# A change to a kernel

A Trainium2 kernel in raw Bass. Each change is traced through the code before it is run; then its result is given, and at the end why.

## The inputs

From the reference program:

~~~python
D_MODEL = 1024
BATCH = 1
SEQ = 512
DEPTH = 2
GRID_W = 64
CTX_LEN = 256
HEAD_DIM = 64
A_HEADS = D_MODEL // 128
A_KV_HEADS = A_HEADS // 4
A_GROUP = A_HEADS // A_KV_HEADS
B_HEADS = D_MODEL // 256
B_VDIM = 2 * HEAD_DIM
A_WIDTH = A_HEADS * HEAD_DIM
B_WIDTH = B_HEADS * B_VDIM
D_MIX = A_WIDTH + B_WIDTH
A_Q = A_HEADS * HEAD_DIM
A_KV = A_KV_HEADS * HEAD_DIM
B_QK = B_HEADS * 2 * HEAD_DIM
B_V = B_HEADS * B_VDIM
COL_SIZES = (A_Q, A_KV, A_KV, B_QK, B_QK, B_V)
D_IN = sum(COL_SIZES)
D_FF = ((8 * D_MODEL // 3 + 127) // 128) * 128
CONV_W = 3
Q_BLOCK = 128
ROPE_THETA = 10000.0
EPS = 1e-6
kernel_name = "hybrid_gqa_diffattn_convffn_dit"
_drawn_inputs = setup_inputs
def setup_inputs(seed: int = 0) -> dict:
    key = jax.random.key(seed)
    ks = jax.random.split(key, 24)
    f32 = jnp.float32
    nrm = lambda k, shape, s: jax.random.normal(k, shape, f32) * s
    return {
        "x": nrm(ks[0], (BATCH, SEQ, D_MODEL), 1.0),
        "c": nrm(ks[1], (BATCH, D_MODEL), 1.0),
        "ctx": nrm(ks[2], (BATCH, CTX_LEN, D_MODEL), 1.0),
        "c_ctx": nrm(ks[3], (D_MODEL,), 1.0),
        "w_ada": nrm(ks[4], (DEPTH, D_MODEL, 6 * D_MODEL), 0.3 * D_MODEL ** -0.5),
        "b_ada": nrm(ks[5], (DEPTH, 6 * D_MODEL), 0.02),
        "g_attn": 1.0 + nrm(ks[6], (DEPTH, D_MODEL), 0.02),
        "w_in": nrm(ks[7], (DEPTH, D_MODEL, D_IN), D_MODEL ** -0.5),
        "g_qa": 1.0 + nrm(ks[8], (DEPTH, HEAD_DIM), 0.02),
        "g_ka": 1.0 + nrm(ks[9], (DEPTH, HEAD_DIM), 0.02),
        "lam_q1": nrm(ks[10], (DEPTH, HEAD_DIM), 0.1),
        "lam_k1": nrm(ks[11], (DEPTH, HEAD_DIM), 0.1),
        "lam_q2": nrm(ks[12], (DEPTH, HEAD_DIM), 0.1),
        "lam_k2": nrm(ks[13], (DEPTH, HEAD_DIM), 0.1),
        "g_sub": 1.0 + nrm(ks[14], (DEPTH, B_VDIM), 0.02),
        "w_o": nrm(ks[15], (DEPTH, D_MIX, D_MODEL), D_MIX ** -0.5),
        "g_ffn": 1.0 + nrm(ks[16], (DEPTH, D_MODEL), 0.02),
        "w_up": nrm(ks[17], (DEPTH, D_MODEL, 2 * D_FF), D_MODEL ** -0.5),
        "conv_w": nrm(ks[18], (DEPTH, CONV_W, 2 * D_FF), CONV_W ** -0.5),
        "conv_b": nrm(ks[19], (DEPTH, 2 * D_FF), 0.02),
        "w_down": nrm(ks[20], (DEPTH, D_FF, D_MODEL), D_FF ** -0.5),
        "g_final": 1.0 + nrm(ks[21], (D_MODEL,), 0.02),
    }
def setup_inputs(seed=0):
    import zlib
    import numpy as np
    out = dict(_drawn_inputs(seed))
    spreads = {}
    factors = {'g_attn': 8.0,
     'g_qa': 8.0,
     'g_ka': 8.0,
     'lam_q1': 8.0,
     'lam_k1': 8.0,
     'lam_q2': 4.483,
     'lam_k2': 3.747,
     'g_sub': 8.0,
     'g_ffn': 8.0,
     'conv_b': 8.0,
     'g_final': 2.742}
    for name, (base, spread) in spreads.items():
        noise = np.random.default_rng([zlib.crc32(name.encode()), seed]).standard_normal(out[name].shape)
        drawn = base * np.exp(spread * noise) if base else spread * noise
        out[name] = __import__('jax').numpy.asarray(drawn.astype(out[name].dtype))
    for name, factor in factors.items():
        out[name] = (out[name] * factor).astype(out[name].dtype)
    return out
~~~

## The kernel

This version passes the check below. Parts that the changes do not touch are left out, as marked.

~~~python
import math
from contextlib import ExitStack
import concourse.bass as bass
from concourse import mybir
D = 1024
DEPTH = 2
SEQ, CTX = 512, 256
TOK = SEQ + CTX
GRID_W = 64
P = 128
HD = 64
KT = D // P
# ... lines 13 to 24 left out
RAW, RING = 2, 4
# ... lines 26 to 50 left out
def in_unit(l, p, c):
    return unit0(l) + (2 * p + c) * IN_UNITS
# ... lines 53 to 60 left out
    after = [[] for _ in range(IN_UNITS + 1)]
    if prev and prev["p"] == 0:
        xs = [(prev, x) for x in prev["tiles"]]
        after[2], after[3] = xs[:1], xs[1:3]
        if ch["p"] == 1:
            older = prev["prev"]
            after[0] = [(older, x) for x in older["tiles"][3:]]
# ... lines 68 to 70 left out
            after[u] = [(prev, x) for x in prev["tiles"][2 * u - 2:2 * u]]
# ... lines 72 to 80 left out
def chunk_plan():
    plan = []
    for l in range(DEPTH):
        last = l == DEPTH - 1
        for p in range(3):
            for c in range(2):
                ch = dict(l=l, p=p, c=c, q=len(plan), unit=in_unit(l, p, c), tiles=[])
                for t in range(TOK // P):
                    full = not (last and t >= SEQ // P)
                    if p == 0:
                        maps = [(0, 2, "k", 8), (4, 2, "q", 0)] if c == 0 else [(0, 6, "q", 2)]
                        v = (2, 2) if c == 0 else None
                    else:
                        maps = [(0, 4, "k", 4), (4, 2, "q", 0)] if c == 0 else [(0, 2, "q", 2)]
                        v = (2, 4) if c == 1 else None
                    cols = (0, CHUNK)
                    if not full:
                        maps = [m for m in maps if m[2] == "k"]
# ... lines 99 to 104 left out
                    ch["tiles"].append(dict(t=t, maps=maps, v=v, cols=cols))
# ... lines 106 to 110 left out
        for x in ch["tiles"]:
# ... lines 112 to 131 left out
def attention_plan(chunks):
    phases = []
    sid = tid = item_id = 0
    buf_user = {}
    for l in range(DEPTH):
        for p in range(3):
# ... lines 138 to 166 left out
            order = []
            tiles = chunks[6 * l + 5]["tiles"] if p == 2 else []
            first = items[0]["S"]
# ... lines 170 to 174 left out
            for i, it in enumerate(items):
# ... lines 176 to 185 left out
                rest = [("S", s) for x in items[n_front:upto] for s in x["S"]]
                n_front = max(n_front, min(upto, len(items)))
                per_t = -(-len(rest) // LEADS)
                for kind, x in back:
                    if kind == "T":
                        order += rest[:per_t]
                        rest = rest[per_t:]
                    order.append((kind, x))
                order += rest
            phases.append(dict(l=l, p=p, items=items, order=order))
    return phases
def backbone(nc, x_in, cc_in, small_in, lam_in, ada_in, w_in, out, x_spill):
# ... lines 198 to 202 left out
    phases = attention_plan(chunks)
    def chunk_of(l, p, c):
        return chunks[6 * l + 2 * p + c]
    def phase_of(l, p):
        return phases[3 * l + p]
    base = -(-nc.sbuf_base // 64) * 64
    KB = 1024
    R_X = base
    R_H = R_X + 35 * KB
    R_QKV = R_H + 48 * KB
    R_O = R_QKV + 48 * KB
    R_W = R_O + 24 * KB
    R_TAB = R_W + 40 * KB
    R_SMALL = R_TAB + 4 * KB
    at = [R_SMALL]
    def place(name, shape, dt, offset):
        return nc.alloc_sbuf_tensor_at(name, shape, dt, offset=offset)
# ... lines 220 to 226 left out
    x_sb = place("x_sb", [P, KT, TOK], f32, R_X)
    p_sb = place("p_sb", [P, PROBS, TOK], f32, R_X)
    ptmp = place("ptmp", [P, TOK], f32, R_X + 24 * KB)
    pt_at = [R_X + 27 * KB, R_X + 31 * KB, R_TAB]
    pt_hi = [place(f"pt_hi{i}", [P, SEQ], f32r, pt_at[i]) for i in range(TURNS)]
    pt_lo = [place(f"pt_lo{i}", [P, SEQ], f32r, pt_at[i] + 2 * KB) for i in range(TURNS)]
    raw = place("raw", [P, 6, CHUNK], f32, R_X)
    raw_01 = place("raw_01", [P, 6, CHUNK], f32, R_O)
    raw_10 = place("raw_10", [P, 6, CHUNK], f32, R_O + 12 * KB)
    raw_20 = place("raw_20", [P, 4, CHUNK], f32, R_O + 18 * KB)
    raw_20c = place("raw_20c", [P, 2, CHUNK], f32, R_TAB)
    rawsq = place("rawsq", [P, 6, CHUNK], f32, R_X + 9 * KB)
    split = place("split", [P, 2, 10, 2, HD], f32, R_X + 18 * KB)
    rope1 = place("rope1", [P, 6, HD], f32, R_X + 28 * KB)
    rope2 = place("rope2", [P, 6, HD], f32, R_X + 28 * KB + 1536)
    roped = place("roped", [P, 2, 6, HD], f32, R_X + 31 * KB)
    c_bc = place("c_bc", [P, 2, D], f32, R_X + 24 * KB)
    sqsum = place("sqsum", [P, TOK], f32, R_X + 32 * KB)
    h_hi = place("h_hi", [P, KT, TOK], f32r, R_H)
    h_lo = place("h_lo", [P, KT, TOK], f32r, R_H + 24 * KB)
    y_sb = place("y_sb", [P, KT, SEQ], f32, R_H)
    osq = place("osq", [P, 2, TOK], f32, R_H)
    dgo = place("dgo", [P, 4, P], f32, R_H + 6 * KB)
    qk = place("qk", [P, 12, TOK], f32r, R_QKV)
    v_hi = place("v_hi", [P, 6, 256], f32r, R_QKV + 36 * KB)
    v_lo = place("v_lo", [P, 6, 256], f32r, R_QKV + 42 * KB)
    oh = place("oh", [P, KT, TOK], f32r, R_QKV)
    ol = place("ol", [P, KT, TOK], f32r, R_QKV + 24 * KB)
    a_hi = place("a_hi", [P, 8, TOK], f32r, R_QKV)
    a_lo = place("a_lo", [P, 8, TOK], f32r, R_QKV + 24 * KB)
    o_sb = place("o_sb", [P, KT, TOK], f32, R_O)
    conv_g = place("conv_g", [P, TOK], f32, R_O)
    conv_v = place("conv_v", [P, TOK], f32, R_O + 3 * KB)
    sqt = place("sqt", [P, 2, TOK], f32, R_O)
    ht = place("ht", [P, 2, TOK], f32, R_O + 6 * KB)
    ada_first = place("ada_first", [P, FIRST_ADA, D], f32, R_H)
# ... lines 263 to 268 stand in the diff
    lamv = place("lamv", [P, DEPTH, 4, HD], f32, R_O)
    w_raw = place("w_raw", [P, RAW, UNIT], f32, R_W)
    w_hi = place("w_hi", [P, RING, UNIT], f32r, R_W + 8 * KB)
    w_lo = place("w_lo", [P, RING, UNIT], f32r, R_W + 24 * KB)
    tabs = place("tabs", [P, 4, 4, HD], f32, R_TAB)
    sm = small("sm", [P, S_END])
# ... lines 275 to 282 left out
    nlam = small("nlam", [P, DEPTH])
# ... lines 284 to 288 left out
    rs = small("rs", [P, 8])
    ri = small("ri", [P, 8])
    rl = small("rl", [P, 8])
    n_sd = small("n_sd", [P, 24])
    n_r = small("n_r", [P, 24])
    assert at[0] <= nc.sbuf_usable_end, (at[0], nc.sbuf_usable_end)
    raw_21 = place("raw_21", [P, 6, CHUNK], f32, R_H)
    split_21 = place("split_21", [P, 2, 10, 2, HD], f32, R_H + 24 * KB)
    rope1_21 = place("rope1_21", [P, 6, HD], f32, R_H + 34 * KB)
    rope2_21 = place("rope2_21", [P, 6, HD], f32, R_H + 34 * KB + 1536)
    roped_21 = place("roped_21", [P, 2, 6, HD], f32, R_H + 37 * KB)
# ... lines 300 to 307 stand in the diff
        if (ch["p"], ch["c"]) == (1, 0):
            return raw_10[:, t, :]
        if (ch["p"], ch["c"]) == (2, 0):
            return raw_20[:, t, :] if t < 4 else raw_20c[:, t - 4, :]
        if (ch["p"], ch["c"]) == (2, 1):
            return raw_21[:, t, :]
# ... lines 314 to 317 left out
    with ctx:
        ps = ctx.enter_context(nc.psum_tensor("ps", [P, 8, 512], f32))
# ... lines 320 to 324 left out
        c_ready = sem("c_ready")
        ada_loaded = [sem("ada_loaded0"), sem("ada_loaded1")]
        first_ada_loaded = [sem(f"first_ada_loaded{i}") for i in range(FIRST_ADA // ADA_GROUP)]
        ada_used = sem("ada_used")
# ... lines 329 to 339 left out
        split_lo_done = sem("split_lo_done")
# ... lines 341 to 346 left out
        exp_done = sem("exp_done")
        recip_done = sem("recip_done")
        scaled_done = sem("scaled_done")
        probs_done = sem("probs_done")
# ... lines 351 to 400 left out
        def wait_unit(e, c, i=0):
            l, r = divmod(c, LAYER_UNITS)
            done_in = l * 6 + min(r, 6 * IN_UNITS) // IN_UNITS
            if r < 6 * IN_UNITS and r % IN_UNITS == IN_UNITS - 1:
                e.wait_ge(acc_done, chunks[l * 6 + r // IN_UNITS]["tiles"][-1]["acc"] + 1)
# ... lines 406 to 413 left out
        def norm_counts(j):
            tiles = sum(n_tiles(g) for g in norms[:j])
            hs = sum(len(g) * KT for g in norms[:j])
            return tiles, hs
# ... lines 418 to 420 left out
        def stat_tiles(s):
            kind, j = s
            return 4 * n_tiles(token_groups(j)) if kind == "sub" else n_tiles(norms[j])
        def stat_index(s):
            return stat_order.index(s)
        def stat_base(s):
# ... lines 427 to 432 stand in the diff
            def load_unit(c, i=0, first=False):
                if not first:
                    sp.wait_ge(w_lo_done, 4 * i + (c - RAW + 1))
                n = unit_width(c)
                sp.dma_start(w_raw[:, c % RAW, 0:n], w_in[4 * i + c, :, 0:n]).then_inc(w_loaded[c % RAW], 16)
# ... lines 438 to 445 stand in the diff
            def units(a, b):
                for c, d in unit_runs(a, b):
                    with sp.Fori(0, (d - c) // RING) as i:
                        for j in range(RING):
                            load_unit(c + j, i)
            load_c()
            sp.dma_start(sm[:, :], small_in).then_inc(small_loaded, 16)
            sp.dma_start(lamv[:, :, :, :].rearrange("p l a k -> p (l a k)"), lam_in).then_inc(small_loaded, 16)
            for g in range(FIRST_ADA // ADA_GROUP):
                a = slice(g * ADA_GROUP, (g + 1) * ADA_GROUP)
                sp.dma_start(ada_first[:, a, :], ada_in[a, :, :].rearrange("a p k -> p a k")) \
                    .then_inc(first_ada_loaded[g], 16)
            sp.dma_start(x_sb[:, :, :], x_in).then_inc(x_loaded, 16)
            for n in range(RING):
                load_unit(n, first=n < RAW)
            a = FIRST_ADA
            for j in range(2):
                load_ada(a + j, first=True)
            for j in range(RING):
                load_unit(RING + j)
# ... lines 466 to 482 stand in the diff
            def load_mid(g):
                b = slice(g * ADA_GROUP, (g + 1) * ADA_GROUP)
                a = slice(MID_ADA + g * ADA_GROUP, MID_ADA + (g + 1) * ADA_GROUP)
                sp.dma_start(ada_first[:, b, :], ada_in[a, :, :].rearrange("a p k -> p a k")) \
                    .then_inc(first_ada_loaded[g], 16)
            for g in range((MID_END - MID_ADA) // ADA_GROUP):
                load_mid(g)
                if g:
                    load_unit(wo_unit(0) + RING + g - 1)
            for d in range(g, KT):
                load_unit(wo_unit(0) + RING + d)
            a = 5 * KT
            for part, n in enumerate(PARTS):
                u = up_unit(0, part) + RING
                with sp.Fori(0, n // 2) as i:
                    for j in (0, 2):
                        for unit in (u + j, u + j + 1):
                            load_unit(unit, i)
                        for tile in (a + j, a + j + 1):
                            load_ada(tile, i)
# ... lines 503 to 506 left out
                else:
                    for j in range(KT):
                        load_unit(u + j)
                        if part == 0 or j % 2 == 0:
                            load_ada(a)
# ... lines 512 to 515 left out
        def _(pool):
# ... lines 517 to 528 left out
            done = RING
            for l in range(DEPTH):
                for at_step, (what, p, *c) in enumerate(LAYER_STEPS):
                    if what == "project":
                        if LAYER_STEPS[at_step + 1][0] == "attend":
                            upto = in_unit(l, p, c[0]) + IN_UNITS + RING
                            units(done, upto)
# ... lines 536 to 569 stand in the diff
                for k, (bank, col) in enumerate(pieces):
                    g = stat_base(s) + cols + k
                    dg = dgo if s[0] == "sub" else dgn
                    pe.wait_ge(diag_done, g + 1)
                    nc.tensor.matmul(ps[:, bank, col:col + P], ones, dg[:, (cols + k) % 4, :],
                                     start=True, stop=True).then_inc(spread_done, 1)
            def norm_stats(j):
# ... lines 577 to 583 left out
            def three(out, lhs, rhs, first, last):
                (lh, ll), (rh, rl_) = lhs, rhs
                nc.tensor.matmul(out, lh, rh, start=first, stop=False)
                nc.tensor.matmul(out, lh, rl_, start=False, stop=False)
                return nc.tensor.matmul(out, ll, rh, start=False, stop=last)
            def turn_tile(ch, x, last_item=None):
# ... lines 590 to 592 left out
                pe.wait_ge(split_lo_done, x["his"])
# ... lines 594 to 605 left out
            def project(l, p, c):
                ch = chunk_of(l, p, c)
# ... lines 608 to 610 left out
                for u in range(IN_UNITS):
# ... lines 612 to 616 left out
                    for x in ch["tiles"]:
                        t = x["t"]
                        if u == 0:
                            if last_item is not None:
                                if t == 0:
                                    pe.wait_ge(exp_done, last_item["S"][-1]["sid"] + 1)
                                elif t == 4:
                                    pe.wait_ge(pt_lo_done, last_item["T"][-1]["tid"] + 1)
                            elif prev:
                                pe.wait_ge(acc_copied, [y["acc"] for y in prev["tiles"] if y["t"] <= t][-1] + 1)
                        c0, c1 = x["cols"]
                        for kk in range(UNIT_K):
                            k = UNIT_K * u + kk
                            tok = slice(t * P, (t + 1) * P)
                            col = slice(kk * CHUNK + c0, kk * CHUNK + c1)
# ... lines 632 to 641 left out
            def attend(l, p):
                ph = phase_of(l, p)
                a, b = chunk_of(l, p, 0), chunk_of(l, p, 1)
                stored = [x["groups"][-1][0] + 1 for x in a["tiles"] + b["tiles"] if "tile" in x]
                stored_a = [x["groups"][-1][0] + 1 for x in a["tiles"] if "tile" in x]
                v_all = [x["vn"] + 1 for ch in (a, b) for x in ch["tiles"] if x["v"]][-1]
                pe.wait_ge(qk_stored, stored_a[-1])
                left = b if p == 2 else chunk_of(l, p + 1, 0)
                pe.wait_ge(acc_copied, left["tiles"][-1]["acc"] + 1)
                complete = False
                for kind, s in ph["order"]:
# ... lines 653 to 661 left out
                    if kind == "S":
                        sid, m = s["sid"], s["m"]
# ... lines 664 to 667 left out
                        if sid >= 2:
                            pe.wait_ge(exp_done, sid - 1)
                        lhs = qk[:, qs, s["q"] * P:(s["q"] + 1) * P]
                        k0 = it["k0"]
                        while k0 < it["k1"]:
                            k1 = min(k0 + 512, it["k1"])
                            at0 = k0 - it["k0"]
                            dst = ps[:, 2 * (sid % 2) + at0 // 512, 0:k1 - k0]
# ... lines 676 to 765 left out
            for l in range(DEPTH):
# ... lines 767 to 772 left out
                first = wo_unit(l)
# ... lines 774 to 797 left out
        def _(act):
            A = nc.scalar.activation
            step = Steps(act, act_step)
# ... lines 801 to 815 left out
            def norm_hi(j):
# ... lines 817 to 820 left out
                stats_sd(("norm", j), n_tiles(groups), D, j)
# ... lines 822 to 829 left out
            def square_x(d, j, groups, i=0):
                T = groups[-1][1]
                n = KT * j + d
                if not (isinstance(i, int) and n < 2):
                    act.wait_ge(sqsum_done, 4 * i + (n - 1))
                A(sqt[:, d % 2, 0:T], x_sb[:, 4 * i + d, 0:T], ACT.Square).then_inc(sq_done, 1)
            def tile_hi(ch, x):
                if x["v"]:
                    s0, n = x["v"]
                    act.wait_ge(acc_copied, x["acc"] + 1)
                    if n == 2:
                        src = raw_of(ch, x["t"])[:, s0 * HD:(s0 + 2) * HD].rearrange("p (k d) -> p k d", k=2) \
                            .unsqueeze(2).broadcast_to([P, 2, 2, HD])
                        dst = v_hi[:, x["t"], :].rearrange("p (k a d) -> p k a d", k=2, a=2)
                    else:
                        src = raw_of(ch, x["t"])[:, s0 * HD:(s0 + n) * HD]
                        dst = v_hi[:, x["t"], :]
                    A(dst, src, ACT.Copy).then_inc(v_hi_done, 1)
# ... lines 848 to 855 left out
                for s0, n, kind, _ in x["maps"]:
# ... lines 857 to 860 left out
                    else:
                        dst = split[:, i, b:b + 2 * n:2, :, :].bitcast(f32r)
                        ins = A(dst, u.unsqueeze(2).broadcast_to([P, n, 2, HD]), ACT.Copy)
# ... lines 864 to 869 left out
                      ps[:, 6 + g % 2, 0:m * P].rearrange("p (m t) -> p m t", m=m), ACT.Copy).then_inc(qk_stored, 1)
            tiles = [x for ch in chunks for x in ch["tiles"] if "tile" in x]
            for n, x in enumerate(tiles):
                if n >= 2:
                    x["prev2"] = tiles[n - 2]["groups"][-1][0] + 1
            def chunk_copies(ch):
# ... lines 876 to 881 stand in the diff
                    A(raw_of(ch, x["t"])[:, c0:c1], ps[:, x["t"], c0:c1], ACT.Copy).then_inc(acc_copied, 1)
                if p == 0:
                    full = [x for x in ch["tiles"] if x["cols"][1] == CHUNK]
                    act.wait_ge(acc_copied, ch["tiles"][-1]["acc"] + 1)
                    n = len(full)
                    buf = raw_01 if c else raw
                    ins = A(rawsq[:, 0:n, :], buf[:, 0:n, :], ACT.Square)
                    if n < len(ch["tiles"]):
                        ins = A(rawsq[:, n:, 0:256], buf[:, n:6, 0:256], ACT.Square)
                    ins.then_inc(raw_squared, 1)
            def head_sd_step(ch):
                if ch["p"] == 0:
                    k = 2 * ch["l"] + ch["c"]
                    act.wait_ge(head_ss_done, k + 1)
                    n = 36 if len(ch["tiles"]) == 6 else 24
# ... lines 897 to 903 left out
            def store_last(xs):
                for _, x in xs[-1:]:
                    tile_store(x)
            def project(l, p, c):
                ch = chunk_of(l, p, c)
                prev = ch["prev"]
# ... lines 910 to 916 stand in the diff
                    turn_tiles(xs)
                    if u == IN_UNITS - 1:
                        store_last(xs)
                        chunk_copies(ch)
                        unit_hi(n + RING)
                    else:
# ... lines 923 to 928 left out
            def attend(l, p):
                waiting = []
                def exponentials(s):
                    it, sid, m = s["item"], s["sid"], s["m"]
                    k = it["k1"] - it["k0"]
                    act.wait_ge(bias_done, sid + 1)
                    if m == 0:
                        dst = p_sb[:, it["slots"][s["qi"]], 0:k]
# ... lines 937 to 939 left out
                    else:
                        dst = ptmp[:, 0:k]
                        if comb_no[sid] > 1:
                            act.wait_ge(probs_done, comb_no[sid] - 1)
                    src = ps[:, 2 * (sid % 2):2 * (sid % 2) + 2, :].rearrange("p a b -> p (a b)")[:, 0:k]
                    A(dst, src, ACT.Exp, bias=nb[:, sid % 8:sid % 8 + 1],
                      accum_out=rs[:, sid % 8:sid % 8 + 1]).then_inc(exp_done, 1)
                for kind, s in phase_of(l, p)["order"]:
                    if kind == "split":
                        while waiting:
                            exponentials(waiting.pop(0))
                        tile_hi(chunk_of(l, p, 1), s)
# ... lines 952 to 955 left out
                    it = s["item"]
                    if kind == "S":
# ... lines 958 to 960 left out
                    elif kind == "T":
                        if s["j"] == 0:
                            while waiting and waiting[0]["item"] is it:
# ... lines 964 to 969 left out
                        A(pt_hi[s["buf"]][:, 0:nq], ps[:, 4 + tid % TURNS, 0:nq], ACT.Copy).then_inc(pt_hi_done, 1)
                        while waiting:
                            exponentials(waiting.pop(0))
                    elif s["j"] == len(it["T"]) - 1:
# ... lines 974 to 977 left out
                        if p == 0:
                            r = slice(HD * (it["h"] % 2), HD * (it["h"] % 2) + HD)
# ... lines 980 to 984 left out
            A(c_bc[:, :, :], c_bc[:, :, :], ACT.Silu).then_inc(c_ready, 1)
# ... lines 986 to 993 left out
            for l in range(DEPTH):
# ... lines 995 to 1020 left out
                if l == 0:
                    act.wait_ge(c_loaded, 48)
                    A(c_bc[:, :, :], c_bc[:, :, :], ACT.Silu).then_inc(c_ready, 1)
# ... lines 1024 to 1028 left out
                for part, n in enumerate(PARTS):
                    pair0 = l * FF_TILES + sum(PARTS[:part])
                    A(act_scrap[:, :], sm[:, 0:1], ACT.Silu)
                    def pairs(i, part=part, pair0=pair0, groups=groups, T=T, l=l):
                        for half in range(2):
                            for gv, buf in enumerate((conv_g, conv_v)):
# ... lines 1035 to 1038 left out
                                for g, (t0, t1) in enumerate(groups):
                                    ins = A(buf[:, t0:t1], ps[:, 2 * (c % 4) + g, 0:t1 - t0], ACT.Identity,
# ... lines 1041 to 1048 left out
                    step.loop(n // 2, 0, pairs)
# ... lines 1050 to 1062 left out
                    act.wait_ge(x_spilled, 16)
            for k in range(KT):
                act.wait_ge(y_done, k + 1)
                act.dma_start(out[:, k, :], y_sb[:, k, :]).then_inc(stored, 16)
            act.wait_ge(stored, 16 * KT)
        @block.vector
        def _(dve):
# ... lines 1070 to 1075 stand in the diff
                elif isinstance(i, int) and MID_ADA <= c < MID_END:
                    dve.wait_ge(first_ada_loaded[(c - MID_ADA) // ADA_GROUP], 32)
                    w = ada_first[:, c - MID_ADA, :]
# ... lines 1079 to 1086 stand in the diff
                    ins = V.tensor_tensor_reduce(junk[:, :], w, silu_c[:, s, :], 1.0, 0.0, ALU.mult, ALU.add,
                                                 dst(s))
                    if s == streams - 1:
                        ins.then_inc(ada_used, 1)
                    else:
                        step(ins)
            def ada_straight(a, b, streams=2):
                for c in range(a, b):
                    ada_tile(c, streams, 0, lambda s: mod[:, s, c:c + 1])
            def add_bias(a, b, streams=2):
                dve.wait_ge(ada_used, b)
                for s in range(streams):
                    step(V.tensor_tensor(mod[:, s, a:b], mod[:, s, a:b], sm[:, S_BADA + a:S_BADA + b], ALU.add))
            def norm_gains(gs, scale_at, gain, streams=2):
                for s in range(streams):
                    step(V.scalar_tensor_tensor(gs[:, s, :], mod[:, s, scale_at:scale_at + KT], 1.0,
                                                sm[:, gain:gain + KT], ALU.add, ALU.mult))
            cos = sm[:, S_COS:S_COS + 4 * HD].rearrange("p (t d) -> p t d", t=4)
            sin = sm[:, S_SIN:S_SIN + 4 * HD].rearrange("p (t d) -> p t d", t=4)
            def rope_tables(l):
                for n, col in enumerate((S_GQ, S_GK)):
                    g = sm[:, col + l * HD:col + (l + 1) * HD]
                    step(V.tensor_tensor(tabs[:, 2 * n, :, :], cos, g.unsqueeze(1).broadcast_to([P, 4, HD]), ALU.mult))
                    gv = g.rearrange("p (a b d) -> p a b d", a=2, b=2)
                    for t in range(4):
                        sv = sm[:, S_SIN + t * HD:S_SIN + (t + 1) * HD].rearrange("p (a b d) -> p a b d", a=2, b=2)
                        ov = tabs[:, 2 * n + 1, t, :].rearrange("p (a b d) -> p a b d", a=2, b=2)
                        for b in range(2):
                            step(V.tensor_tensor(ov[:, :, b, :], sv[:, :, b, :], gv[:, :, 1 - b, :], ALU.mult))
            def stats_scales(s, cols, banks_of):
                no = stat_index(s) + 1
                dve.wait_ge(sd_done, no)
                step(V.reciprocal(n_r[:, 0:cols], n_sd[:, 0:cols]))
            def diag(s, k):
# ... lines 1121 to 1124 left out
                V.tensor_scalar(dg[:, k % 4, :], ident, n_r[:, k:k + 1], None, ALU.mult).then_inc(diag_done, 1)
            def add_squares(d, j, groups, i=0):
                T = groups[-1][1]
                dve.wait_ge(sq_done, 4 * i + (KT * j + d + 1))
                if not (isinstance(i, int) and d == 0):
# ... lines 1130 to 1133 left out
            def norm(j):
# ... lines 1135 to 1151 left out
                for k in range(KT):
                    for g, (t0, t1) in enumerate(groups):
                        scale = sm[:, S_GFIN + k:S_GFIN + k + 1] if final else gs[:, g, k:k + 1]
                        if final:
                            dst, done = y_sb[:, k, t0:t1], y_done
                        else:
                            dst, done = ht[:, k % 2, t0:t1], ht_done
                            if k >= 2:
                                dve.wait_ge(h_lo_done, hs + (k - 2) * len(groups) + g + 1)
                        V.scalar_tensor_tensor(dst, x_sb[:, k, t0:t1], scale, ps[:, 6 + g, 0:t1 - t0],
                                               ALU.mult, ALU.mult).then_inc(done, 1)
# ... lines 1163 to 1171 left out
                nt = len(ch["tiles"])
                rows = [(0, nt, 0, 6)] if ch["tiles"][-1]["cols"][1] == CHUNK else [(0, 4, 0, 6), (4, 6, 0, 4)]
# ... lines 1174 to 1184 left out
            def rope_tile(ch, x):
# ... lines 1186 to 1189 left out
                if x["tile"] >= 2:
                    dve.wait_ge(split_lo_done, x["prev2_his"])
                p = ch["p"]
                last = len(x["maps"]) - 1
                for n, (s0, m, kind, _) in enumerate(x["maps"]):
# ... lines 1195 to 1198 left out
                    dst = roped[:, i, s0:s0 + m, :]
                    if t >= SEQ // P:
                        if p == 0:
                            col = (S_GQ if kind == "q" else S_GK) + ch["l"] * HD
                            ins = V.tensor_tensor(dst, src, sm[:, col:col + HD].unsqueeze(1).broadcast_to([P, m, HD]),
                                                  ALU.mult)
                        else:
                            ins = V.tensor_copy(dst, src)
                    else:
# ... lines 1208 to 1213 left out
                        step.mark(V.tensor_tensor(r1, src, ct.unsqueeze(1).broadcast_to([P, m, HD]), ALU.mult))
# ... lines 1215 to 1217 left out
                        for b in range(2):
                            step.mark(V.tensor_tensor(ov[:, :, :, b, :], sv[:, :, :, 1 - b, :],
                                                      tv[:, :, b, :].unsqueeze(1).broadcast_to([P, m, 2, 16]),
                                                      ALU.mult))
                        step.wait()
                        ins = V.tensor_tensor(dst, r1, rope2[:, s0:s0 + m, :], ALU.add)
                    if n == last:
                        ins.then_inc(rope_done, 1)
                    else:
                        step.mark(ins)
            def tile_lo(ch, x):
# ... lines 1229 to 1231 left out
                for n, (s0, m, kind, _) in enumerate(x["maps"]):
                    dve.wait_ge(split_hi_done, x["his"] - len(x["maps"]) + n + 1)
                    u = roped[:, i, s0:s0 + m, :]
                    if kind == "q":
                        ins = V.scalar_tensor_tensor(split[:, i, b:b + m, 1, :], u, SCALE, split[:, i, b:b + m, 0, :],
                                                     ALU.mult, ALU.subtract)
                        b += m
                    else:
                        ins = V.tensor_tensor(split[:, i, b + 1:b + 2 * m:2, :, :],
                                              u.unsqueeze(2).broadcast_to([P, m, 2, HD]),
                                              split[:, i, b:b + 2 * m:2, :, :], ALU.subtract)
                        b += 2 * m
                    ins.then_inc(split_lo_done, 1)
# ... lines 1245 to 1258 left out
            tiles = [x for ch in chunks for x in ch["tiles"] if "tile" in x]
            for n, x in enumerate(tiles):
                if n >= 2:
                    x["prev2_his"] = tiles[n - 2]["his"]
            def turn_chunk(ch):
# ... lines 1264 to 1267 left out
                for x in ch["tiles"]:
# ... lines 1269 to 1274 left out
                    before = x if "tile" in x else None
                    if x["v"]:
                        values_lo(ch, x)
                if before:
                    tile_lo(ch, before)
            def project(l, p, c):
                ch = chunk_of(l, p, c)
# ... lines 1282 to 1308 stand in the diff
                def pt_rest(s):
                    tid = s["tid"]
                    nq = s["item"]["t1"] - s["item"]["t0"]
                    dve.wait_ge(pt_hi_done, tid + 1)
                    V.tensor_tensor(pt_lo[s["buf"]][:, 0:nq], ps[:, 4 + tid % TURNS, 0:nq],
                                    pt_hi[s["buf"]][:, 0:nq].bitcast(f32), ALU.subtract).then_inc(pt_lo_done, 1)
                sums, rests = [], []
                ch = chunk_of(l, p, 1)
                for kind, s in phase_of(l, p)["order"]:
# ... lines 1318 to 1328 left out
                    it = s["item"]
                    if kind == "S":
                        sid = s["sid"]
                        k = it["k1"] - it["k0"]
                        dve.wait_ge(scores_done, sid + 1)
                        src = ps[:, 2 * (sid % 2):2 * (sid % 2) + 2, :].rearrange("p a b -> p (a b)")[:, 0:k]
                        V.tensor_reduce(nb[:, sid % 8:sid % 8 + 1], src, AX.X, ALU.max, negate=True) \
# ... lines 1336 to 1341 left out
                    elif kind == "T":
                        while sums and (sums[0][0]["item"] is it or sums[0][1]):
# ... lines 1344 to 1352 left out
            step.mark(V.memset(eps[:, :], EPS))
            V.memset(zero[:, :], 0.0).then_inc(a_lo_done, 1)
            dve.wait_ge(small_loaded, 32)
            for l in range(DEPTH):
                for n in range(2):
                    step(V.tensor_tensor_reduce(ht[:, 0, 0:HD],
                                                lamv[:, l, 2 * n, :], lamv[:, l, 2 * n + 1, :], 1.0, 0.0,
                                                ALU.mult, ALU.add, lamw[:, 2 * l + n:2 * l + n + 1]))
            V.tensor_scalar(gsub[:, 0:1], sm[:, S_GSUB:S_GSUB + 1], 1.0 - LAM_INIT[0], None, ALU.mult) \
                .then_inc(lam_sum, 1)
            step(V.tensor_scalar(gsub[:, 1:2], sm[:, S_GSUB + 1:S_GSUB + 2], 1.0 - LAM_INIT[1], None, ALU.mult))
            dve.wait_ge(c_ready, 1)
            ada_straight(0, FIRST_ADA)
# ... lines 1366 to 1369 left out
            for l in range(DEPTH):
                step(V.tensor_tensor(nlam[:, l:l + 1], lamw[:, 2 * l + 1:2 * l + 2], lamw[:, 2 * l:2 * l + 1],
                                     ALU.subtract))
                step(V.tensor_scalar(nlam[:, l:l + 1], nlam[:, l:l + 1], -LAM_INIT[l], None, ALU.add))
# ... lines 1374 to 1376 left out
            for l in range(DEPTH):
# ... lines 1378 to 1411 left out
                for d in range(KT):
                    update(wo_unit(l) + d, 2 * KT, d)
                    add_squares(d, 2 * l + 1, groups)
                    if l == 0:
                        if d == 0:
                            dve.wait_ge(c_ready, 3)
# ... lines 1418 to 1422 left out
                for part, n in enumerate(PARTS):
                    pair0 = l * FF_TILES + sum(PARTS[:part])
                    ada0 = 5 * KT + 2 * sum(PARTS[:part]) + (KT if part else 0)
                    def pairs(i, part=part, pair0=pair0, l=l, groups=groups, T=T, ada0=ada0):
                        for half in range(2):
                            for gv, buf in enumerate((conv_g, conv_v)):
# ... lines 1429 to 1431 left out
                                for tap in range(2):
                                    w = wcol + 2 * tap
                                    for g, (t0, t1) in enumerate(groups):
                                        dst = buf[:, t0 + 1:t1] if tap == 0 else buf[:, t0:t1 - 1]
# ... lines 1436 to 1442 left out
                                    if tap == 0:
                                        step.wait()
# ... lines 1445 to 1457 left out
                        if l == 0:
                            dve.wait_ge(ada_used, 4 * i + (ada0 + 4))
# ... lines 1460 to 1484 left out
def kernel(x, c, ctx, c_ctx, w_ada, b_ada, g_attn, w_in, g_qa, g_ka, lam_q1, lam_k1, lam_q2, lam_k2,
# ... lines 1486 to 1494 left out
    def tiles(w):
# ... lines 1496 to 1557 left out
~~~

## The check

Each version is built for the chip and then run in the instruction-level simulator with its race detector on. The run must end, and the outputs must be finite and agree with the reference within bounds. A version can fail by a data race, a semaphore race, a deadlock, NaN or inf, wrong values, a read of memory that it has not written, or a refusal by the build. The simulator fills memory that was never written with NaN and refuses most reads of bytes that still belong to an earlier tile.

## Change 1, to the kernel above

~~~diff
--- before.py
+++ after.py
@@ -263,6 +263,8 @@
     ada_b = [place(f"ada_b{i}", [P, D], f32, R_O + (14 + 4 * i) * KB) for i in range(2)]
     ada_junk = place("ada_junk", [P, D], bf16, R_O + 12 * KB)
     c_inner = place("c_inner", [P, 2, D], f32, R_X + 9 * KB)
+    ada_early = [place("ada_early0", [P, D], f32, R_X + 4608), place("ada_early1", [P, D], f32, R_TAB)]
+    junk_early = place("junk_early", [P, D], bf16, R_O + 21 * KB)
     ada_inner = [place("ada_inner0", [P, D], f32, R_O + 12 * KB), place("ada_inner1", [P, D], f32, R_TAB)]
     junk_inner = place("junk_inner", [P, D], bf16, R_O + 16 * KB)
     dgn = place("dgn", [P, 4, P], f32, R_O + 22 * KB)
@@ -300,8 +302,12 @@
     def turn_buffers(ch):
         return (split_21, rope1_21, rope2_21, roped_21) if (ch["p"], ch["c"]) == (2, 1) \
             else (split, rope1, rope2, roped)
-    def is_inner(c, i=0):
-        return isinstance(i, int) and 3 * KT <= c < 4 * KT
+    def ada_place(c, i=0):
+        if isinstance(i, int) and 3 * KT <= c < 3 * KT + 4:
+            return ada_early[c % 2], c_inner, junk_early
+        if isinstance(i, int) and 3 * KT + 4 <= c < 4 * KT:
+            return ada_inner[c % 2], c_inner, junk_inner
+        return ada_b[c % 2], c_bc, ada_junk
     def raw_of(ch, t):
         if (ch["p"], ch["c"]) == (0, 1):
             return raw_01[:, t, :]
@@ -427,6 +433,15 @@
             return sum(stat_tiles(r) for r in stat_order[:stat_index(s)])
         sub_oh = [sum(KT * len(token_groups(k)) for k in range(l)) for l in range(DEPTH)]
         sub_sq = [sum(4 for k in range(l)) for l in range(DEPTH)]
+        scaled_no, comb_no = {}, {}
+        divided = {}
+        for ph in phases:
+            for kind, s in ph["order"]:
+                if kind == "S" and s["m"] == s["item"]["maps"] - 1:
+                    scaled_no[s["sid"]] = len(scaled_no) + 1
+                    divided[s["sid"] - s["m"]] = len(scaled_no)
+                if kind == "S" and s["m"] == 1:
+                    comb_no[s["sid"]] = len(comb_no) + 1
         block = ctx.enter_context(nc.Block())
         @block.sync
         def _(sp):
@@ -438,8 +453,7 @@
             def load_ada(c, i=0, first=False):
                 if not first:
                     sp.wait_ge(ada_used, 4 * i + (c - 1))
-                dst = ada_inner if is_inner(c, i) else ada_b
-                sp.dma_start(dst[c % 2][:, :], ada_in[4 * i + c, :, :]).then_inc(ada_loaded[c % 2], 16)
+                sp.dma_start(ada_place(c, i)[0][:, :], ada_in[4 * i + c, :, :]).then_inc(ada_loaded[c % 2], 16)
             def load_c(dst=c_bc):
                 sp.dma_start(dst[:, :, :].rearrange("p a k -> p (a k)"),
                              cc_in.partition_broadcast(P)).then_inc(c_loaded, 16)
@@ -466,17 +480,26 @@
                 if j:
                     load_ada(a + 2 * j)
                     load_ada(a + 2 * j + 1)
-            u = in_unit(0, 2, 0)
+            u = in_unit(0, 1, 1)
             units(2 * RING, u + RING)
             sp.wait_ge(pv_done, phase_of(0, 0)["items"][-1]["T"][-1]["tid"] + 1)
             load_c(c_inner)
-            sp.wait_ge(split_lo_done, chunk_of(0, 1, 0)["tiles"][-1]["his"])
-            for a in range(3 * KT, 3 * KT + 4):
-                load_ada(a, first=a < 3 * KT + 2)
+            a = 3 * KT
+            for j in range(2):
+                load_ada(a + j, first=True)
             for j in range(RING):
                 load_unit(u + RING + j)
-            for a in range(3 * KT + 4, 4 * KT):
-                load_ada(a)
+            load_ada(a + 2)
+            load_ada(a + 3)
+            sp.wait_ge(split_lo_done, chunk_of(0, 1, 0)["tiles"][-1]["his"])
+            load_ada(a + 4)
+            load_ada(a + 5)
+            u = in_unit(0, 2, 0)
+            load_unit(u + RING)
+            load_ada(a + 6)
+            load_ada(a + 7)
+            for j in range(1, RING):
+                load_unit(u + RING + j)
             units(u + 2 * RING, wo_unit(0) + RING)
             sp.wait_ge(o_lo_done, sub_oh[1])
             load_c()
@@ -536,34 +559,24 @@
                             done = upto
                         continue
                     for kind, s in phase_of(l, p)["order"]:
-                        if kind != "S" or s["m"]:
+                        if kind != "S" or s["m"] != s["item"]["maps"] - 1:
                             continue
                         it, sid = s["item"], s["sid"]
                         k = it["k1"] - it["k0"]
                         pool.wait_ge(recip_done, sid + 1)
+                        if s["m"]:
+                            pool.wait_ge(probs_done, comb_no[sid])
                         buf = p_sb[:, it["slots"][s["qi"]], 0:k]
-                        nc.gpsimd.tensor_tensor(buf, buf, ri[:, sid % 8:sid % 8 + 1].broadcast_to([P, k]),
+                        r = (sid - s["m"]) % 8
+                        nc.gpsimd.tensor_tensor(buf, buf, ri[:, r:r + 1].broadcast_to([P, k]),
                                                 ALU.mult).then_inc(scaled_done, 1)
                 upto = min(up_unit(l, 0) + RING, N_UNITS)
                 units(done, upto)
                 end = min(unit0(l + 1) + RING, N_UNITS)
                 units(upto, end)
                 done = end
-        scaled_no = {}
-        for ph in phases:
-            for kind, s in ph["order"]:
-                if kind == "S" and s["m"] == 0:
-                    scaled_no[s["sid"]] = len(scaled_no) + 1
-        comb_no = {}
-        for ph in phases:
-            for kind, s in ph["order"]:
-                if kind == "S" and s["m"] == 1:
-                    comb_no[s["sid"]] = len(comb_no) + 1
         def wait_probs(e, it):
-            if it["maps"] == 1:
-                e.wait_ge(scaled_done, scaled_no[it["S"][-1]["sid"]])
-            else:
-                e.wait_ge(probs_done, comb_no[it["S"][-1]["sid"]])
+            e.wait_ge(scaled_done, scaled_no[it["S"][-1]["sid"]])
         @block.tensor
         def _(pe):
             def spread_stats(s, cols, pieces):
@@ -876,6 +889,8 @@
                 q, l, p, c = ch["q"], ch["l"], ch["p"], ch["c"]
                 for x in ch["tiles"]:
                     act.wait_ge(acc_done, x["acc"] + 1)
+                    if l == 0 and (p, c) == (1, 1) and x["t"] == 3:
+                        act.wait_ge(ada_used, 3 * KT + 4)
                     if l == 0 and (p, c) == (2, 0) and x["t"] == 4:
                         act.wait_ge(ada_used, 4 * KT)
                     c0, c1 = x["cols"]
@@ -910,7 +925,7 @@
                 after = turn_schedule(chunks, ch)
                 for u in range(IN_UNITS):
                     n = ch["unit"] + u
-                    if l == 0 and (p, c) == (2, 0) and u == 0:
+                    if l == 0 and (p, c) == (1, 1) and u == 0:
                         act.wait_ge(c_loaded, 32)
                         A(c_inner[:, :, :], c_inner[:, :, :], ACT.Silu).then_inc(c_ready, 1)
                     xs = after[u]
@@ -1070,6 +1085,7 @@
             V = nc.vector
             step = Steps(dve, dve_step)
             def ada_tile(c, streams, i, dst):
+                buf, silu_c, junk = ada_place(c, i)
                 if isinstance(i, int) and c < FIRST_ADA:
                     dve.wait_ge(first_ada_loaded[c // ADA_GROUP], 16)
                     w = ada_first[:, c, :]
@@ -1079,8 +1095,7 @@
                 else:
                     loads = c - FIRST_ADA if c < MID_ADA else c - FIRST_ADA - (MID_END - MID_ADA)
                     dve.wait_ge(ada_loaded[c % 2], 32 * i + 16 * (loads // 2 + 1))
-                    w = (ada_inner if is_inner(c, i) else ada_b)[c % 2][:, :]
-                silu_c, junk = (c_inner, junk_inner) if is_inner(c, i) else (c_bc, ada_junk)
+                    w = buf[:, :]
                 if not isinstance(i, int) or c > 0:
                     dve.wait_ge(ada_used, 4 * i + c)
                 for s in range(streams):
@@ -1282,27 +1297,29 @@
                 if ch["after"] is not None:
                     dve.wait_ge(pv_done, phase_of(l, ch["after"])["items"][-1]["T"][-1]["tid"] + 1)
                 if l == 0 and (p, c) == (2, 0):
-                    dve.wait_ge(c_ready, 2)
-                    ada_straight(3 * KT, 3 * KT + 4)
+                    ada_straight(3 * KT + 4, 4 * KT)
                 if ch["prev"]:
                     turn_chunk(ch["prev"])
                 elif l == 0:
                     ada_straight(2 * KT, 3 * KT)
                     add_bias(2 * KT, 3 * KT)
-                if l == 0 and (p, c) == (2, 0):
-                    ada_straight(3 * KT + 4, 4 * KT)
+                if l == 0 and (p, c) == (1, 1):
+                    dve.wait_ge(c_ready, 2)
+                    ada_straight(3 * KT, 3 * KT + 4)
             def attend(l, p):
                 def finish(s):
                     it, sid = s["item"], s["sid"]
                     k = it["k1"] - it["k0"]
                     c = slice(sid % 8, sid % 8 + 1)
                     dve.wait_ge(exp_done, sid + 1)
+                    if sid - 8 in divided:
+                        dve.wait_ge(scaled_done, divided[sid - 8])
                     ins = V.reciprocal(ri[:, c], rs[:, c])
                     ins.then_inc(recip_done, 1)
                     if s["m"] == 1:
                         dve.wait_ge(recip_done, sid + 1)
-                        step(V.tensor_scalar(rl[:, c], ri[:, c], nlam[:, l:l + 1], None, ALU.mult))
-                        dve.wait_ge(scaled_done, scaled_no[sid - 1])
+                        first = slice((sid - 1) % 8, (sid - 1) % 8 + 1)
+                        step(V.tensor_scalar(rl[:, c], ri[:, c], nlam[:, l:l + 1], rs[:, first], ALU.mult, ALU.mult))
                         buf = p_sb[:, it["slots"][s["qi"]], 0:k]
                         V.scalar_tensor_tensor(buf, ptmp[:, 0:k], rl[:, c], buf, ALU.mult, ALU.add) \
                             .then_inc(probs_done, 1)
~~~

### Trace

1. The hunks in order.
   - Placement adds `ada_early` (R_X+4608 and R_TAB, 4 KiB each) and `junk_early` (R_O+21 KB, 2 KiB).
   - `ada_place` replaces `is_inner`: tiles 24..27 go to early, 28..31 to inner.
   - `scaled_no` and `comb_no` are hoisted, and `divided` is new.
   - `load_ada` uses the new map.
   - The SP order around `c_inner`, tiles 24..31 and units 16..23 changes.
   - Pool now scales at the last map, with the ri of map 0. `wait_probs` always uses `scaled_done`.
   - ACT gains a wait on `ada_used` before raw t=3 of chunk (1,1). The Silu moves to (1,1).
   - DVE `ada_tile` uses the new map, and `project` moves tiles 24..27 to (1,1).
   - `finish` gains a `scaled_done` wait, loses the old one, and reads `rs` of the other map.

2. Sizes. `rawsq` sits 9 KB above `raw`, so a tile row is 1536 bytes and CHUNK is 384. `raw` t=3 starts at 4608, so `ada_early0` covers R_X 4608..8704, within t=3..5. `c_inner` starts at 9216, clear of it. `junk_early` covers R_O 21..23 KB. `raw_10` ends at 21 KB. `raw_20` t=2 and t=3 cover 21..24 KB, `dgn` covers 22..24 KB, and `o_sb` row 7 covers 21..24 KB.

3. Is R_X+4608 free when tile 24 is loaded? SP first does `sp.wait_ge(pv_done, phase_of(0, 0)["items"][-1]["T"][-1]["tid"] + 1)`. The last product follows every transpose of `p_sb`. R_TAB holds `pt_hi[2]` and `pt_lo[2]`, read by those products, and the same wait covers them. `tabs` also lies at R_TAB, but attention phase 0 already overwrites it there, so rope for p=1 cannot depend on it. Free.

4. Does ACT overwrite `ada_early0` with raw (1,1)? Tiles t=0..2 end at byte 4608 exactly. For t=3 the added `act.wait_ge(ada_used, 3 * KT + 4)` is 28, reached after tile 27's last read. Tiles 4 and 5 follow on ACT. Closed.

5. Could `junk_early` collide with `raw_20` t=2, written by ACT in (2,0), whose own wait only comes at t=4? ACT already passed `ada_used` ≥ 28 in (1,1), and no later tile writes `junk_early`. `dgn` belongs to the norms, whose next use is after attention, when DVE has itself waited for `ada_used` ≥ 28 (at tile 28). `o_sb` row 7 comes in a later phase, after `raw_20`. No collision.

6. Reuse of load buffers. Tile 26 overwrites 24 after `ada_used` ≥ 25, and tile 27 overwrites 25 after ≥ 26. Tile 28 (R_O+12 KB, formerly `raw_10`) follows `split_lo_done` of chunk (1,0) and ≥ 27. Tile 29 at R_TAB follows ≥ 28, so 27 has been read. `raw_20c` still waits for 32. Each parity semaphore gets its next increment only after DVE consumed the earlier tile. Tiles 24 and 25 go without an `ada_used` wait, but phase 0 lies after DVE finished tile 23, so `16 * (loads // 2 + 1)` stays unambiguous.

7. Does SP deadlock? The printed layout gives four units a chunk with RING 4, so (1,1) starts at unit 12 and (2,0) at 16. Loads 8..15 come first. Load 15 waits `w_lo_done` 14, and Pool makes lo parts up to unit 15 before attend(0) (`upto` = 8+4+4 = 16). Then pv, `c_inner`, tiles 24 and 25. Loads 16 and 17 need 15 and 16, already there. Loads 18 and 19 need lo of units 16 and 17; ACT makes those hi parts at u=0 and u=1 of (1,1), before `chunk_copies` and its new wait. So SP reaches tile 26 while ACT sits at t=3.

8. DVE in (1,1) runs `turn_chunk` of (1,0), then waits `c_ready` 2. ACT issued the Silu at u=0, after `c_loaded` 32, which SP's load of `c_inner` meets. The turn's ACT partners come in `turn_tiles(xs)`, before `chunk_copies`. Tiles 24 and 25 raise `ada_used` to 26, SP loads 26 and 27, it reaches 28, and ACT resumes. No cycle.

9. In (2,0), DVE does 28..31 first. SP has loaded 28 and 29, then load 20 needs lo count 19, thus unit 18, whose hi part ACT made at u=2 of (1,1). Tiles 30 and 31 follow `ada_used` 29 and 30, both from DVE. Loads 21..23 come after, then `units(24, ...)`. The unit sequence 16..19, 20, 21..23 has no gap or repeat.

10. The algebra. Before: p0·r0 + nlam·r1·p1. Now `rl` = r1·nlam·s0, then buf = p1·rl + p0, and Pool multiplies by r0. With s0·r0 = 1 this is equal. `tensor_scalar` takes two [P,1] fp32 scalars of one dtype; the Trainium skill's page on DVE scalar operands allows two pointer scalars when they share a dtype.

11. Orders in `finish`. Dropping `dve.wait_ge(scaled_done, scaled_no[sid - 1])` is matched: Pool no longer touches the buffer before the combine, since `pool.wait_ge(probs_done, comb_no[sid])` precedes its multiply. DVE reads map 0's exponentials and `rs` after `exp_done` sid+1, and ACT issues exps in sid order. PE reads through `wait_probs`, indexed by the last S, which is the very key entered in `scaled_no`.

12. Is `rs[(sid-1)%8]` overwritten by exp sid+7 before DVE reads it? For two-map items the next m=1 exp is sid+2, and it waits `probs_done` of this combine, which follows the stepped `rl`. Exp sid+7 is later on ACT. In the phase's last items the next phase's exps wait on bias values that DVE issues afterwards. Closed.

13. Is `ri` of map 0 overwritten by `finish(sid+8)` while Pool reads it? `if sid - 8 in divided` waits for that exact scale; first trips 0..7 have no key. For an m=1 slot only DVE reads it. Take sids 0 and 1 with two maps: `divided[0]`=1 and finish(8) waits 1; Pool needs finish(1), earlier on DVE. No cycle. Pool's loop filter and the hoisted counter share the order and the condition, so numbers match across phases.

14. Slot reuse of `p_sb` by ACT is in left-out lines 937 to 939. PE's transposes follow `scaled_done`, so a wait on those transposes would also cover Pool's later multiply.

15. Weighing. The riskiest new access is ACT's raw (1,1) t=3 over `ada_early0`, closed by `act.wait_ge(ada_used, 3 * KT + 4)`. Next is the late read of `ri`, closed by the `divided` wait. No fault stands on the printed lines, so the forecast is that the version passes.

Verdict before the run: it passes the check (chance of passing: 88 in 100).

### Result

The version passed the check.

## Why change 1 passed

A near version failed with a data race:

~~~text
RaceCondition: Single-core race (core 0)
WRITE(ri_120) without proper synchronization with prior op READ(ri_120) which is Pool instruction #78, but this WRITE is only synchronized with Pool instructions through #75.
Prior Instruction I-853 :  PL TensorTensor wait:S[probs_done]>=1 out=[dt.float32@p_sb_50_set:[[6144, 128], [1, 768]]] in=[dt.float32@p_sb_50_set:[[6144, 128], [1, 768]], dt.float32@ri_120_set:[[8, 128], [0, 768]]] op=AluOpType.mult  update:S[scaled_done]++1
Current Instruction I-14033 : DVE Reciprocal wait:S[exp_done]>=57 out=[dt.float32@ri_120_set:[[8, 128], [1, 1]]] in=[dt.float32@rs_119_set:[[8, 128], [1, 1]]]  update:S[recip_done]++1
~~~

From that version to this one:

~~~diff
--- before.py
+++ after.py
@@ -435,8 +435,10 @@
         sub_sq = [sum(4 for k in range(l)) for l in range(DEPTH)]
         scaled_no, comb_no = {}, {}
+        divided = {}
         for ph in phases:
             for kind, s in ph["order"]:
                 if kind == "S" and s["m"] == s["item"]["maps"] - 1:
                     scaled_no[s["sid"]] = len(scaled_no) + 1
+                    divided[s["sid"] - s["m"]] = len(scaled_no)
                 if kind == "S" and s["m"] == 1:
                     comb_no[s["sid"]] = len(comb_no) + 1
@@ -1311,4 +1313,6 @@
                     c = slice(sid % 8, sid % 8 + 1)
                     dve.wait_ge(exp_done, sid + 1)
+                    if sid - 8 in divided:
+                        dve.wait_ge(scaled_done, divided[sid - 8])
                     ins = V.reciprocal(ri[:, c], rs[:, c])
                     ins.then_inc(recip_done, 1)
~~~

The weakest place is the reuse of an `ri` slot. The change moves Pool's multiply from map 0 to the last map, after the combine, yet it still reads the reciprocal of map 0 through `r = (sid - s["m"]) % 8`. It also drops `dve.wait_ge(scaled_done, scaled_no[sid - 1])`, which in the kernel before this change made DVE wait for map 0's multiply before combining, so a later reciprocal in that slot came after it.

The replacement is `dve.wait_ge(scaled_done, divided[sid - 8])` before `V.reciprocal(ri[:, c], rs[:, c])`.

The near version lacks only this wait and its table. Its message names the pair: a Pool multiply with `probs_done>=1`, the first combine, reads `ri_120`; a DVE Reciprocal with `exp_done>=57`, so sid 56, rewrites it. Slot 56 % 8 is 0, the slot of sid 48, so the first two-map query has sids 48 and 49. DVE was ordered only through Pool #75, not #78.

In this version `divided[48]` is 49, so finish(56) waits for that multiply. It cannot block: the multiply needs finish(49), earlier on DVE. The deciding rule, a cross-engine write after a read needs proper synchronization with that read, comes from the message.

The trace in hindsight. The forecast was right. Step 13 decided it, asking the very question the near version's run answers.

Its example is false: "Take sids 0 and 1 with two maps". The message puts the first combine at sid 49, so sids 0 to 47 have one map. `divided[0]` is still 1, but its multiply needs only finish(0); the two-map case begins at `divided[48]` = 49.

Step 14 rested on left-out lines and said so. Step 7's four units a chunk, step 12's "the next m=1 exp is sid+2" and step 5's time for the writes of `o_sb` row 7 also lean on left-out lines. The pass settles these doubts for the simulator; nothing here was run on a chip.

To carry over. When a change moves one engine's read of a ring slot later and removes a wait, find the next write to that same slot, here eight sids on, and the wait that orders it after the moved read.
